# A change to a kernel

A Trainium2 kernel in Tile. Each change is traced through the code before it is run; then its result is given, and at the end why.

## The inputs

From the reference program:

~~~python
D_MODEL = 1024
BATCH = 1
SEQ = 2048
DEPTH = 1
MEM_LEN = 256
HEAD_DIM = 64
CHUNK = 128
A_GROUPS = 4
A_WIDTH = D_MODEL // 2
A_GROUP_W = A_WIDTH // A_GROUPS
SWA_HEADS = 4
SWA_KV_HEADS = 2
SWA_WIDTH = SWA_HEADS * HEAD_DIM
SWA_KV_WIDTH = SWA_KV_HEADS * HEAD_DIM
WINDOW = 128
MEM_HEADS = 4
MEM_WIDTH = MEM_HEADS * HEAD_DIM
MIX_WIDTH = A_WIDTH + SWA_WIDTH + MEM_WIDTH
IN_WIDTH = 2 * A_WIDTH + SWA_WIDTH + 2 * SWA_KV_WIDTH + MEM_WIDTH + MIX_WIDTH
N_BUCKETS = 32
MAX_DISTANCE = 128
EPS = 1e-6
NEG = -1e30
kernel_name = "hymba_gmlp_swa_sink_memxattn_layer"
_drawn_inputs = setup_inputs
def setup_inputs(seed: int = 0) -> dict:
    key = jax.random.key(seed)
    ks = jax.random.split(key, 16)
    f32 = jnp.float32
    x = jax.random.normal(ks[0], (BATCH, SEQ, D_MODEL), f32)
    mem = jax.random.normal(ks[1], (BATCH, MEM_LEN, D_MODEL), f32)
    pre_norm_g = 1.0 + 0.05 * jax.random.normal(ks[2], (DEPTH, D_MODEL), f32)
    post_norm_g = 1.0 + 0.05 * jax.random.normal(ks[3], (DEPTH, D_MODEL), f32)
    mem_norm_g = 1.0 + 0.05 * jax.random.normal(ks[4], (DEPTH, D_MODEL), f32)
    w_in = jax.random.normal(ks[5], (DEPTH, D_MODEL, IN_WIDTH), f32) * D_MODEL ** -0.5
    w_mem_kv = jax.random.normal(ks[6], (DEPTH, D_MODEL, 2 * MEM_WIDTH), f32) * D_MODEL ** -0.5
    v_norm_g = 1.0 + 0.05 * jax.random.normal(ks[7], (DEPTH, A_WIDTH), f32)
    v_norm_b = 0.02 * jax.random.normal(ks[8], (DEPTH, A_WIDTH), f32)
    w_spatial = jax.random.normal(ks[9], (DEPTH, A_GROUPS, CHUNK, CHUNK), f32) * CHUNK ** -0.5
    b_spatial = 1.0 + 0.1 * jax.random.normal(ks[10], (DEPTH, A_GROUPS, CHUNK), f32)
    attn_sinks = 0.5 * jax.random.normal(ks[11], (DEPTH, SWA_HEADS), f32)
    rel_bias = 0.5 * jax.random.normal(ks[12], (N_BUCKETS, SWA_HEADS), f32)
    w_out = jax.random.normal(ks[13], (DEPTH, MIX_WIDTH, D_MODEL), f32) * MIX_WIDTH ** -0.5
    return {"x": x, "mem": mem, "pre_norm_g": pre_norm_g, "post_norm_g": post_norm_g,
            "mem_norm_g": mem_norm_g, "w_in": w_in, "w_mem_kv": w_mem_kv,
            "v_norm_g": v_norm_g, "v_norm_b": v_norm_b, "w_spatial": w_spatial,
            "b_spatial": b_spatial, "attn_sinks": attn_sinks, "rel_bias": rel_bias,
            "w_out": w_out}
def setup_inputs(seed=0):
    import zlib
    import numpy as np
    out = dict(_drawn_inputs(seed))
    spreads = {}
    factors = {'mem_norm_g': 8.0,
     'v_norm_g': 16.544,
     'v_norm_b': 42.891,
     'attn_sinks': 64.0,
     'b_spatial': 5.411,
     'rel_bias': 8.0}
    for name, (base, spread) in spreads.items():
        noise = np.random.default_rng([zlib.crc32(name.encode()), seed]).standard_normal(out[name].shape)
        drawn = base * np.exp(spread * noise) if base else spread * noise
        out[name] = __import__('jax').numpy.asarray(drawn.astype(out[name].dtype))
    for name, factor in factors.items():
        out[name] = (out[name] * factor).astype(out[name].dtype)
    return out
~~~

## The kernel

This version passes the check below. Parts that the changes do not touch are left out, as marked.

~~~python
import math
from contextlib import ExitStack
import concourse.bass as bass
import concourse.tile as tile
from concourse import mybir
from concourse.masks import make_identity
from concourse._compat import with_exitstack
F32 = mybir.dt.float32
F32R = mybir.dt.float32r
AF = mybir.ActivationFunctionType
ALU = mybir.AluOpType
AX = mybir.AxisListType
P = 128
D = 1024
KC = D // P
SEQ = 2048
TS = 512
NT = SEQ // TS
# ... lines 19 to 26 stand in the diff
N_UNITS = 34
W_OPS = ("B11", "B21", "B22", "T1", "T2", "T3", "T4")
STORE_AFTER = 6
LATE = ((U_Z + 6, 0), (U_Z + 7, 0), (U_V, 1), (U_V + 1, 1), (U_V + 2, 1))
TURN_SLOT = 30
# ... lines 32 to 38 stand in the diff
          (22, (4,), "xk"), (25, (5,), "xk"), (28, (6,), "xk"), (31, (7,), "xk")))
MAKES = ((32, 33, 35, 36, 38, 39, 41, 42), (66, 68, 70, 72, 76, 79, 85, 88), (20, 22, 24, 26, 29, 31, 33, 35))
A_SLOTS = ((14, 5, 8, 13, 34, 8, 11),) + ((7, 5, 8, 13, 28, 7, 10),) * 3
H_AT = ((0, 1), (2, 3), (2, 3), (0, 1))
SPARE = 4
LAST_SEQ = (("T1", 0), ("B21", 0), ("T1", 1), ("B22", 0), ("B21", 1), ("T1", 2),
            ("B22", 1), ("B21", 2), ("T1", 3), ("B22", 2), ("B21", 3), ("B22", 3))
FIRST_OPS = ("B11", "T2", "T3", "T4")
SEQ_A = tuple((op, g) for op in FIRST_OPS for g in range(4)) + LAST_SEQ
# ... lines 48 to 54 stand in the diff
    tc: tile.TileContext,
    x: bass.AP,
    xT: bass.AP,
    mem: bass.AP,
    memT: bass.AP,
    wst: bass.AP,
    cols: bass.AP,
# ... lines 62 to 68 left out
):
# ... lines 70 to 75 left out
    sp = phase.enter_context(tc.tile_pool(name="sp", bufs=2))
    tiny = phase.enter_context(tc.tile_pool(name="tiny", bufs=2))
    ps_mm = ctx.enter_context(tc.tile_pool(name="ps_mm", bufs=4, space=PSUM))
    ps_t = ctx.enter_context(tc.tile_pool(name="ps_t", bufs=4, space=PSUM))
    dram = ctx.enter_context(tc.tile_pool(name="dram", bufs=1, space=bass.MemoryType.DRAM))
    ctx.enter_context(tc.manual_schedule(engines={mybir.EngineType.PE, mybir.EngineType.SP}))
    def f32(ap):
        return ap.bitcast(F32)
    aside = []
    def split(hi, lo, src, lo_engine=None, urgent=False):
        a = nc.scalar.copy(hi, src)
        b = (lo_engine or nc.vector).tensor_tensor(lo, src, f32(hi), ALU.subtract)
        if urgent:
            given["scalar"], given["vector"] = a, b
    given = {}
    def behind_given():
        edges = ExitStack()
        for ins in given.values():
            edges.enter_context(tc.issue_after(ins.ins))
        return edges
    order = []
    for t in range(NT):
# ... lines 98 to 108 left out
    def new_spare(half, raw=False):
        name = f"s4{'ab'[half]}"
        spare[half] = hp.tile([P, 2, D], F32 if raw else F32R, tag=name, name=name)
        return spare[half]
    def pair_of(w):
        return w.rearrange("p s n -> p (s n)").rearrange("p (i s n) -> p i s n", i=2, s=2)
    def at_slot(i, s, k):
        return hs[i][:, s, k] if i < 4 else spare[k // 2][:, s, k % 2 * TS : k % 2 * TS + TS]
    def h(t, s, k):
        return at_slot(H_AT[t][k // 4], s, k % 4)
    def quarter(i, n):
        return hs[i][:, :, 2 * n : 2 * n + 2, :].rearrange("p s k n -> p s (k n)")
    ring = [wp.tile([P, 2, D], F32R, name=f"ring{i}", bufs=1) for i in range(3)]
    spare_ring = new_spare(0)
    free = ring + [spare_ring]
    in_use = {}
    split_d = dram.tile([U_O, P, 2, D], F32, name="split_d")
# ... lines 126 to 131 stand in the diff
    ys2_d = dram.tile([4, P, TS], F32, name="ys2_d")
    made, stores = set(), []
    def raw_tile(name, shape=(P, D)):
        return wp.tile(list(shape), F32, tag="wraw", name=name, bufs=3)
    def piece_of(op, g, n=1):
        src, c = {"B11": (wst[U_U : U_U + 4], 0), "B21": (wst[U_U : U_U + 4], 1), "B22": (wst[U_Z : U_Z + 4], 1),
                  "T1": (tu_d, 0), "T4": (tu_d, 1), "T3": (tz_d, 0), "T2": (tz_d, 1)}[op]
        return src[g : g + n][:, :, c * 512 : c * 512 + 512].rearrange("u p n -> p u n")
    def load_unit(i):
# ... lines 141 to 153 left out
        for c in (slice(0, 512), slice(512, D)) if i == 0 else (slice(0, D),):
            nc.sync.dma_start(raws[i][:, c], wst[u][:, c])
            yield
    def split_unit(i):
# ... lines 158 to 163 left out
        raw = raws.pop(i)
        if u == "A":
            w = pair_of(w)
            with behind_given():
                split(w[:, :, 0], w[:, :, 1], raw, nc.vector)
            return
        for c in (slice(0, 512), slice(512, D)) if i == 0 else (slice(0, D),):
            if i == 0:
                split(w[:, 0, c], w[:, 1, c], raw[:, c])
                continue
            with behind_given() if (u, t) in LATE else ExitStack():
                split(w[:, 0, c], w[:, 1, c], raw[:, c], nc.vector)
# ... lines 176 to 199 left out
    def rms_rstd(ss, n, eps, name, tag=""):
        c = ss.shape[-1]
        a = tiny.tile([P, c], F32, tag=f"rs_a{c}", name=f"rsa_{name}")
        nc.vector.tensor_scalar(a, ss, 1.0 / n, eps, ALU.mult, ALU.add)
        r = tiny.tile([P, c], F32, tag=f"rs_r{c}{tag}", name=f"rsr_{name}")
        nc.gpsimd.tensor_tensor(r, a, mhalf[:, :c], ALU.pow)
        return r
# ... lines 207 to 216 left out
    hot_t = sp.tile([33, 383], F32, tag="xk", name="hot_t", bufs=2)
# ... lines 218 to 220 left out
    for _ in range(8):
        nc.tensor.matmul(warm, ident, ident, start=True, stop=True)
    g_pre, g_mem = colt[:, 0:8], colt[:, 8:16]
    def first_stats():
        ss = tiny.tile([P, 4], F32, tag="ss", name="ss_0")
        for i in range(4):
# ... lines 227 to 230 left out
            nc.scalar.activation(xs, xs, AF.Square, accum_out=ss[:, i : i + 1])
            if i < 3:
                yield
        yield rms_rstd(ss, D, EPS, "x0", "x")
    rstd_d = dram.tile([NT, TS], F32, name="rstd_d")
    def next_stats(t):
        r = {}
        parts = tiny.tile([P, 2, 4], F32, tag="ss2", name=f"ss2_{t}")
        def load(n):
            i, c = divmod(n, 2)
            r[n] = sp.tile([P, TS], F32, tag="xk", name=f"xs_{t}_{n}", bufs=2)
            rows = x[t * TS : (t + 1) * TS].rearrange("(p i) d -> p i d", i=4)
            nc.sync.dma_start(r[n], rows[:, i, c * 512 : c * 512 + 512])
        def square(n):
            i, c = divmod(n, 2)
            with behind_given():
                nc.scalar.activation(r[n], r[n], AF.Square, accum_out=parts[:, c, i : i + 1])
        def rstd():
            ss = tiny.tile([P, 4], F32, tag="ss", name=f"ss_{t}")
            nc.vector.tensor_tensor(ss, parts[:, 0], parts[:, 1], ALU.add)
            r["rstd"] = rms_rstd(ss, D, EPS, f"x{t}", "x")
        def to_dram():
            nc.sync.dma_start(rstd_d[t].rearrange("(p i) -> p i", i=4), r["rstd"])
        def from_dram():
            late["bcs", t] = sp.tile([P, TS], F32, tag="bcs", name=f"bcs_{t}", bufs=2)
            nc.sync.dma_start(late["bcs", t], rstd_d[t : t + 1].broadcast_to([P, TS]))
        for n, s in enumerate((0, 3, 7, 10, 14, 17, 21, 24)):
            yield s, lambda n=n: load(n)
            yield s + 6, lambda n=n: square(n)
        yield 31, rstd
        yield 33, to_dram
        yield 36, from_dram
    def along(rstd, t):
        bc = ps_t.tile([P, TS], F32, tag="t", name=f"bc_{t}")
        for i in range(4):
            nc.tensor.matmul(bc[:, i * P : (i + 1) * P], rstd[:, i : i + 1].broadcast_to([P, P]),
                             ident, start=True, stop=True)
        bcs = sp.tile([P, TS], F32, tag="bcs", name=f"bcs_{t}", bufs=2)
        nc.vector.tensor_copy(bcs, bc)
        return bcs
    def first_h(xk, k):
        g = g_pre[:, k : k + 1]
        hi = h(0, 0, k)
        if k == 0:
            nc.scalar.mul(hi[:, 0:256], xk[:, 0:256], g)
            nc.vector.tensor_scalar(hi[:, 256:TS], xk[:, 256:TS], g, None, ALU.mult)
        else:
            nc.scalar.mul(hi, xk, g)
        nc.vector.scalar_tensor_tensor(h(0, 1, k), xk, g, f32(hi), ALU.mult, ALU.subtract)
    raw_x = {}
    def load_x(t, ks, tag):
        if len(ks) == 1:
            raw_x[t, ks[0]] = sp.tile([P, TS], F32, tag=tag, name=f"xk_{t}_{ks[0]}", bufs=1 if tag == "oh" else 2)
            nc.sync.dma_start(raw_x[t, ks[0]], xT[t, ks[0]])
            return
        a = sp.tile([P, len(ks), TS], F32, tag=tag, name=f"xj_{t}_{ks[0]}", bufs=1)
        step = ks[1] - ks[0]
        nc.sync.dma_start(a, xT[t, ks[0] : ks[-1] + 1 : step].rearrange("k p n -> p k n"))
        for i, k in enumerate(ks):
            raw_x[t, k] = a[:, i]
# ... lines 291 to 299 stand in the diff
        n = 0
        for k in range(KC):
            for wi, hi in ((0, 0), (0, 1), (1, 0)):
                nc.tensor.matmul(ps, w[:, wi, k * P : (k + 1) * P], h(t, hi, k),
                                 start=(n == 0), stop=(n == 3 * KC - 1))
                n += 1
            if k % 2 and k < KC - 1:
                slot()
        if end:
            end()
        if t == 0 and scaled:
            sc = sp.tile([P, TS], F32, tag="a", name=f"sc_{tag}", bufs=3)
            nc.vector.tensor_tensor(sc, ps, late["bcs"], ALU.mult)
            ps = sc
        return ps
    wsp = cp.tile([P, 4, P], F32, name="wsp")
    bsp_t = sp.tile([P, 512], F32, tag="xk", name="bsp_t", bufs=2)
# ... lines 317 to 321 left out
    vec_d = dram.tile([4, 383], F32, name="vec_d")
    def load_constants():
# ... lines 324 to 327 left out
        nc.vector.tensor_scalar(g_v, colt[:, 16:20], 0.5, None, ALU.mult)
        nc.gpsimd.affine_select(wsp, wsp, [[0, 4], [1, P]], ALU.is_ge, 0.0, base=0, channel_multiplier=-1)
    def bias_constants():
        ad = ps_t.tile([P, 4, P], F32, tag="t", name="ad")
        nc.tensor.matmul(ad, ones, wsp, start=True, stop=True)
        for g in range(4):
            nc.vector.scalar_tensor_tensor(addend[:, g, :], ad[:, g, :], colt[:, 20 + g : 21 + g],
                                           bsp_t[:, g * P : (g + 1) * P], ALU.mult, ALU.add)
        nc.vector.tensor_scalar(addend, addend, 0.5, None, ALU.mult)
# ... lines 337 to 342 left out
    def bias_rows():
        src = bass.AP(tensor=vec_d.tensor, offset=vec_d.offset, ap=[[1, P], [383, 4], [1, 256]])
        late["rows"] = sp.tile([P, 4, 256], F32, tag="O", name="bias_rows", bufs=1)
        nc.sync.dma_start(late["rows"], src)
    def bias_turned():
        for i in range(2):
            hs = slice(2 * i, 2 * i + 2)
            bt = ps_t.tile([P, 2, 256], F32, tag="t", name=f"bt_{i}")
            nc.tensor.matmul(bt, turn, late["rows"][:, hs, :], start=True, stop=True)
# ... lines 352 to 354 left out
    def prep_memory():
        mts = []
        for i in range(2):
            mts.append(sp.tile([P, 4, MEM], F32, tag=f"S{2 + i}", name=f"mt_{i}", bufs=1))
            nc.sync.dma_start(mts[i], memT[:, 4 * i : 4 * i + 4, :])
        ssm = tiny.tile([P, 2], F32, tag="ssm", name="ssm", bufs=1)
        for i in range(2):
            ms = raw_tile(f"ms_{i}")
            nc.sync.dma_start(ms, mem[i * P : (i + 1) * P, :])
            nc.scalar.activation(ms, ms, AF.Square, accum_out=ssm[:, i : i + 1])
        late["rstd_mem"] = rms_rstd(ssm, D, EPS, "mem")
        yield
        mT = lambda s, k: h(1, s, k)[:, 0:MEM]
        for k in range(KC):
            g, src = g_mem[:, k : k + 1], mts[k // 4][:, k % 4, :]
            nc.scalar.mul(mT(0, k), src, g)
            nc.vector.scalar_tensor_tensor(mT(1, k), src, g, f32(mT(0, k)), ALU.mult, ALU.subtract)
            if k % 4 == 3:
                yield mT
    def memory_along():
        bc = ps_t.tile([P, MEM], F32, tag="t", name="bc_mem")
        for i in range(2):
            nc.tensor.matmul(bc[:, i * P : (i + 1) * P], late["rstd_mem"][:, i : i + 1].broadcast_to([P, P]),
                             ident, start=True, stop=True)
        late["bcs_mem"] = sp.tile([P, MEM], F32, tag="oh", name="bcs_mem", bufs=1)
        nc.scalar.mul(late["bcs_mem"], bc, SCALE)
    def project_memory(mT, slot):
        for u in range(4):
            w = weight_unit((U_MK if u < 2 else U_MV) + u % 2, 0)
            ps = ps_mm.tile([P, MEM], F32, tag="mm", name=f"gm_{u}")
            n = 0
            for k in range(KC):
                for wi, hi in ((0, 0), (0, 1), (1, 0)):
                    nc.tensor.matmul(ps, w[:, wi, k * P : (k + 1) * P], mT(hi, k),
                                     start=(n == 0), stop=(n == 3 * KC - 1))
                    n += 1
                if k % 4 == 3:
                    slot()
            if u == 3:
                turn_values(2)
            if u < 2:
                mks = sp.tile([P, MEM], F32, tag="e", name=f"mks_{u}", bufs=3)
                nc.vector.tensor_tensor(mks, ps, late["bcs_mem"], ALU.mult)
                for e in range(2):
                    h = 2 * u + e
                    src = mks[64 * e : 64 * e + 64, :]
                    split(MK[0:64, h, 0, :], MK[0:64, h, 1, :], src)
                    nc.scalar.copy(MK[64:128, h], f32(MK[0:64, h]))
            else:
                mvs = sp.tile([P, MEM], F32, tag="e", name=f"mvs_{u}", bufs=3)
                nc.scalar.copy(mvs, ps)
                late[u] = mvs
    def turn_values(u):
        tp = ps_mm.tile([P, 2, 2, 64], F32, tag="mm", name=f"mvt_{u}")
        for i in range(2):
            nc.tensor.transpose(tp[:, i].rearrange("p a b -> p (a b)"), late[u][:, i * P : (i + 1) * P], ident)
        hs = slice(2 * (u - 2), 2 * (u - 2) + 2)
        for i in range(2):
            r, hi = late["rstd_mem"][:, i : i + 1], MV[:, i, hs, 0, :]
            nc.scalar.mul(hi, tp[:, i], r)
            nc.vector.scalar_tensor_tensor(MV[:, i, hs, 1, :], tp[:, i], r, f32(hi), ALU.mult, ALU.subtract)
# ... lines 416 to 418 left out
    def split_heads(ps, tag, shape_tag):
        S = sp.tile([P, 2, TS], F32R, tag=shape_tag, name=f"S_{tag}", bufs=1)
        for e in range(2):
            src = ps[64 * e : 64 * e + 64, :]
            nc.scalar.copy(S[0:64, e, :], src)
            nc.vector.tensor_tensor(S[64:128, e, :], src, f32(S[0:64, e, :]), ALU.subtract)
        return S
    def queue_aside(scalar, vector):
        given["scalar"], given["vector"] = scalar, vector
# ... lines 428 to 435 left out
    def window_unit(t, c, S, O, done):
        tag = f"b{t}_{c}"
        first = t == 0 and c == 0
        scale = late["rstd_q"][:, c : c + 1] if t == 0 else SCALE
# ... lines 440 to 443 left out
        for kv in range(2):
            hs = slice(2 * kv, 2 * kv + 2)
            lg = ps_t.tile([P, 2, 256], F32, tag="t", name=f"l_{tag}_{kv}")
            for e in range(2):
                for s in range(2):
                    nc.tensor.matmul(lg[:, e, :], S[kv][:, e, c * P : (c + 1) * P],
                                     keys[t][:, kv, s, c * P : c * P + 256], start=(s == 0), stop=(s == 1))
            if first:
                nc.vector.scalar_tensor_tensor(Lc[:, hs, :P], lg[:, :, P:], scale, bias[:, hs, P:], ALU.mult, ALU.add)
                continue
            L = sp.tile([P, 2, 256], F32, tag="L", name=f"L_{tag}_{kv}", bufs=4)
            nc.vector.scalar_tensor_tensor(L, lg, scale, bias[:, hs, :], ALU.mult, ALU.add)
# ... lines 456 to 461 left out
        yield
# ... lines 463 to 467 left out
        split(own[:, 0], own[:, 1], tp, urgent=True)
# ... lines 469 to 474 left out
        yield
        o = ps_t.tile([P, 2, 256], F32, tag="t", name=f"o_{tag}")
        terms = [(w, s) for s in range(2) for w in ((1,) if first else (0, 1))]
        for kv in range(2):
            for n, (w, s) in enumerate(terms):
# ... lines 480 to 484 left out
        for e in range(2):
            nc.vector.tensor_tensor(O[64 * e : 64 * e + 64, :, c * P : (c + 1) * P],
                                    o[0:64, :, e * P : (e + 1) * P], oh[:, :, e * P : (e + 1) * P], ALU.add)
        done()
    pTs = {}
    def memory_unit(t, h, cc, S, O, done):
        tag = f"c{t}_{h}_{cc}"
        lg = ps_t.tile([P, 2, 256], F32, tag="t", name=f"l_{tag}")
        for e in range(2):
            q0 = (2 * cc + e) * P
            for s in range(2):
                nc.tensor.matmul(lg[:, e, :], S[:, h % 2, q0 : q0 + P], MK[:, h, s, :],
# ... lines 497 to 501 left out
        if t == 0:
            nc.vector.tensor_tensor(nm, nm, late["rstd"][:, 2 * cc : 2 * cc + 2], ALU.mult)
        for e in range(2):
            scale = late["rstd"][:, 2 * cc + e : 2 * cc + e + 1] if t == 0 else 1.0
            nc.scalar.activation(p[:, e, :], lg[:, e, :], AF.Exp, bias=nm[:, e : e + 1], scale=scale,
                                        accum_out=den[:, e : e + 1])
        normalise(p, den)
        yield
# ... lines 510 to 516 left out
        split(pT[:, 0, :, cc], pT[:, 1, :, cc], tp, urgent=True)
        yield
        if cc == 0:
            return
        o = ps_t.tile([P, TS], F32, tag="t", name=f"o_{tag}")
        for n, (s, j) in enumerate(((0, 0), (0, 1), (1, 0), (1, 1))):
            nc.tensor.matmul(o, MV[:, j, h].rearrange("p a b -> p (a b)"),
                             pT[:, s, j].rearrange("p a b -> p (a b)"), start=(n == 0), stop=(n == 3))
        oh = sp.tile([64, TS], F32, tag="oh", name=f"oh_{tag}", bufs=1)
        given["scalar"] = nc.scalar.copy(oh, o[64:128, :])
# ... lines 527 to 541 stand in the diff
    def silu2(ps, tag, out_tag, bufs):
        G = sp.tile([P, TS], F32, tag=out_tag, name=f"Z_{tag}", bufs=bufs)
        given["scalar"] = nc.scalar.activation(G, ps, AF.Tanh, scale=0.5)
        given["vector"] = nc.vector.scalar_tensor_tensor(G, G, 1.0, ps, ALU.add, ALU.mult)
        return G
    tick, stores_due = [0], []
    def store_later(dst, src, slots=STORE_AFTER):
# ... lines 549 to 553 left out
    def minus(out, a, b):
        nc.vector.tensor_tensor(out, a, b, ALU.subtract)
    def halves(f, *args):
        return [lambda half=half: f(*args, half) for half in range(2)]
    def weight_operands(j):
        r = {}
        places = ((lambda: quarter(0, 0), lambda: quarter(0, 1), lambda: quarter(1, 0), lambda: quarter(1, 1),
                   lambda: new_spare(0), lambda: new_spare(1), lambda: spare[0]),
# ... lines 562 to 565 left out
        def operand(op, raw):
            w = places[W_ORDER.index(op)]()
            with behind_given():
                for c in (slice(0, 512), slice(512, D)):
                    split(w[:, 0, c], w[:, 1, c], r[raw][:, c])
            store_later(wo_d[op][j], f32(w), 4)
        def difference(new, a, b, at):
            r[new] = r[at]
            for c in (slice(0, 512), slice(512, D)):
                nc.vector.tensor_tensor(r[new][:, c], r[a][:, c], r[b][:, c], ALU.subtract)
        work = [[lambda: operand("B11", "11"), lambda: difference("T1", "12", "11", "11")],
                [lambda: operand("T1", "T1")],
                [lambda: operand("B22", "22"), lambda: difference("T3", "22", "12", "12")],
                [lambda: operand("T3", "T3"), lambda: difference("T2", "22", "T1", "22")],
                [lambda: operand("T2", "T2")],
                [lambda: operand("B21", "21"), lambda: difference("T4", "21", "T2", "21")],
                [lambda: operand("T4", "T4")]]
        for block, s in zip(("11", "12", "22", "21"), ((-1, 0, 0, 16), (30, 30, 33, 56))[j]):
            yield s, lambda block=block: load(block)
        for s, fs in zip(WO_SLOTS[j], work):
            for f in fs:
                yield s, f
# ... lines 588 to 594 stand in the diff
                r["u"], r["z"] = (raw_tile(f"t{n}_{g}") for n in "uz")
            nc.sync.dma_start(r["u"], wst[U_U + g])
            nc.sync.dma_start(r["z"], wst[U_Z + g])
        def difference(into, i, a, ia, b, ib):
            c = [slice(512 * x, 512 * x + 512) for x in (i, ia, ib)]
            nc.vector.tensor_tensor(r[into][:, c[0]], r[a][:, c[1]], r[b][:, c[2]], ALU.subtract)
        def store():
            store_later(tu_d[g], r["u"], 2)
            store_later(tz_d[g], r["z"], 2)
        s = T_SLOTS[g][1]
        yield s, load
        for n, x in enumerate((("u", 0, "z", 0, "u", 0), ("z", 0, "z", 1, "z", 0),
                               ("z", 1, "z", 1, "u", 0), ("u", 1, "u", 1, "z", 1))):
            yield s + 6 + 2 * n, lambda x=x: difference(*x)
        yield s + 12, store
    def first_sums():
        def some(k, s, tags):
            r = {}
            def load():
# ... lines 614 to 617 left out
                else:
                    for i, block in enumerate(("11", "21", "22")):
                        r[block] = sp.tile([P, 2, TS], F32, tag=f"S{i + 1}", name=f"ya_{block}", bufs=1)
# ... lines 621 to 623 left out
            def combine(into, a, b):
                for half in range(2):
                    nc.vector.tensor_tensor(r[into][:, half], r[a][:, half], r[b][:, half], ALU.subtract)
            yield s, load
            yield s + 7, lambda: combine("11", "11", "21")
            yield s + 9, lambda: combine("22", "22", "11")
            yield s + 9, lambda: store_later(ys2_d[k : k + 2].rearrange("k p n -> p k n"), r["22"], 4)
        yield from some(0, -22, None)
        yield from some(2, -12, None)
    def mix(t, g, vg, a):
# ... lines 634 to 636 left out
        nc.vector.scalar_tensor_tensor(a.rearrange("p (a b) -> p a b", a=4), pg, g_v[:, g : g + 1],
                                       addend[:, g, None, :].broadcast_to([P, 4, P]), ALU.mult, ALU.add)
    def set_a(p):
        t0, t1 = 2 * p, 2 * p + 1
        (a, b), (c, d) = H_AT[t0], H_AT[t1]
        places = {"B11": a, "T2": SPARE, "T3": c, "T4": d, "T1": a, "B21": b, "B22": SPARE}
# ... lines 643 to 651 left out
        for n, (load_at, mix_at) in enumerate(MIX_SLOTS):
            t, g = (t1, t0)[n % 2], n // 2
            add_jobs(t1, [(load_at, lambda t=t, g=g: ahead(t, g)), (mix_at, lambda t=t, g=g: spatial(t, g))])
        def product(n, banks, first, then):
# ... lines 656 to 660 left out
            for k in range(4):
                for wi, hi in ((0, 0), (0, 1), (1, 0)):
                    nc.tensor.matmul(banks[g], w[:, wi, k * P : k * P + P], at_slot(places[op], hi, k),
                                     start=first and i == 0, stop=i == 11, skip_group_check=not first)
                    i += 1
                if k == 1:
                    slot()
            then(g, banks[g])
            slot()
        held = {}
        c1 = [sp.tile([P, 2, TS], F32, tag=f"S{i}", name=f"c1_{p}_{i}", bufs=1) for i in range(2)]
# ... lines 672 to 678 left out
        def keep_u3(g, bank):
            if g % 2 == 0:
                both = sp.tile([P, 2, TS], F32, tag=f"S{2 + g // 2}", name=f"u3_{p}_{g}", bufs=1)
# ... lines 682 to 684 left out
        def times(x, y):
            nc.vector.tensor_tensor(x, x, y, ALU.mult)
        def keep_u(g, bank):
# ... lines 688 to 690 left out
            if g < 2:
                U[g] = sp.tile([P, TS], F32, tag="ZB", name=f"U_{p}_{g}", bufs=2)
            gelu(bank, f"u{t1}_{g}", U[g])
        def added(x, bank):
            nc.vector.tensor_tensor(x, bank, x, ALU.add)
            return x
        def end_z1(g, bank):
            times(U[g], silu2(added(u3[g], bank), f"z{t1}_{g}", "G", 2))
            store_later(yd[t1, g], U[g], 6)
        def end_u0(g, bank):
            gelu(added(c1[g], bank), f"u{t0}_{g}", c1[g])
            times(c1[g], gate[t0, g])
        def end_z0(g, bank):
            times(c1[g], silu2(added(u2[:, g], bank), f"z{t0}_{g}", "G", 2))
# ... lines 705 to 712 left out
            op, g = SEQ_A[n]
            if op == "T1":
                Y[g] = ps_mm.tile([P, TS], F32, tag="mm", name=f"Y{g}_{p}")
            if op == "B21":
                Z[g] = ps_t.tile([P, TS], F32, tag="t", name=f"Z{g}_{p}")
            product(n, Z if op == "B21" else Y, op != "B22", lasts[op])
# ... lines 719 to 754 stand in the diff
    def y_operand(src, slot, s, tag):
        r = {}
        def load():
            r[0] = sp.tile([P, 4, TS], F32, tag=tag, name=f"yr_{slot}", bufs=1)
            nc.sync.dma_start(r[0], src.rearrange("k p n -> p k n"))
        def operand(k):
            split(at_slot(slot, 0, k), at_slot(slot, 1, k), r[0][:, k], nc.vector)
        yield s, load
        for k in range(4):
            yield s + 5 + k, lambda k=k: operand(k)
    jobs, stages, at = {}, {}, [0]
    def load_operand(op, i):
        for j in range(2):
            there = wo_d[op][j]
            if i == SPARE:
# ... lines 770 to 772 left out
    def add_jobs(t, pairs):
        for s, job in pairs:
            assert BASE[t] + s >= at[0], (t, s)
            jobs.setdefault(BASE[t] + s, []).append(job)
    def slot():
# ... lines 778 to 784 left out
    def attention(t, SB, SC, O, ZB):
# ... lines 786 to 789 left out
        def finish(name, k, z):
            for i in range(2):
                nc.vector.scalar_tensor_tensor(ZB[z + i], O[name][:, i, :], 0.5, ZB[z + i], ALU.mult, ALU.mult)
                store_later(yd[t, k + i], ZB[z + i], 4)
# ... lines 794 to 809 left out
        if t == 0:
            add_jobs(t, [(TURN_SLOT + 1, lambda: turn_values(3))])
    def next_h(t):
        add_jobs(t, ((NEXT_STATS[t] + s, job) for s, job in next_stats(t + 1)))
        for s, ks, tag in LOADS[t]:
            add_jobs(t, [(s, lambda ks=ks, tag=tag: load_x(t + 1, ks, tag))])
        for k in range(KC):
            add_jobs(t, [(MAKES[t][k], lambda k=k: make_h(t + 1, k))])
    for t in range(NT):
        if t + 1 < NT:
            next_h(t)
        for g in range(4):
# ... lines 822 to 831 stand in the diff
            for j in range(2):
                add_jobs(t, weight_operands(j))
        if t == 3:
            add_jobs(t, h_sums(1))
            add_jobs(t, y_operand(yd[0, 0:4], H_AT[3][0], 60, "pT"))
            add_jobs(t, y_operand(ys2_d, H_AT[2][0], 74, "pT"))
            add_jobs(t, [(62, lambda: load_operand("B11", H_AT[3][1])), (83, lambda: load_operand("T3", H_AT[2][1]))])
        vps = [ps_mm.tile([P, TS], F32, tag="mm", name=f"v_{t}_{i}") for i in range(4)]
        if t == 0:
            xj = []
            for j in range(4):
                xj.append(sp.tile([P, 2, TS], F32, tag=f"S{j}", name=f"xj_{j}", bufs=1))
                for n, _ in enumerate(load_unit(j)):
                    ks = slice(n, n + 1) if j == 0 else slice(0, 2)
                    nc.sync.dma_start(xj[j][:, ks], xT[t, 2 * j : 2 * j + 2][ks].rearrange("k p n -> p k n"))
# ... lines 847 to 850 left out
        for j in range(4):
            if t == 0:
                for kk in range(2):
                    first_h(xj[j][:, kk, :], 2 * j + kk)
            w = weight_unit(U_V + j, t)
            if t == 0 and j in (1, 2):
                late["rstd"] = next(stats)
            passes = [(hi, wi, kk) for hi, wi in ((0, 0), (1, 0), (0, 1)) for kk in range(2)]
# ... lines 859 to 862 left out
            for n, (i, hi, wi, kk) in enumerate(steps):
                nc.tensor.matmul(vps[i], h(t, hi, 2 * j + kk)[:, i * P : (i + 1) * P],
                                 w[:, wi, kk * 512 : (kk + 1) * 512],
                                 start=(j == 0 and (hi, wi, kk) == passes[0]),
                                 stop=(j == 3 and (hi, wi, kk) == passes[-1]))
                if n % 6 == 5:
                    slot()
            if t == 0 and j == 0:
                bias_vector()
            if t == 0 and j == 1:
                bias_rows()
            if t == 0 and j == 3:
                load_constants()
# ... lines 876 to 893 stand in the diff
                nc.scalar.activation(G[:, g * P : (g + 1) * P], G[:, g * P : (g + 1) * P], AF.Identity,
                                     bias=nb[:, g : g + 1], scale=rv[:, g : g + 1])
            nc.scalar.dma_start(vhat_d[t, i], G)
        KK = keys[t] = sp.tile([P, 2, 2, P + TS], F32R, tag="KK", name=f"KK_{t}", bufs=1)
        if t == 0:
            zero = sp.tile([P, 256], F32, tag="oh", name="zero", bufs=1)
            nc.vector.memset(zero, 0.0)
# ... lines 901 to 905 left out
        def rstd_along():
            if t == 0:
                late["bcs"] = along(late["rstd"], t)
                late["rstd_q"] = tiny.tile([P, 4], F32, tag="rstd_q", name="rstd_q", bufs=1)
                nc.vector.tensor_scalar(late["rstd_q"], late["rstd"], SCALE, None, ALU.mult)
        svs = group(weight_unit(U_SV, t), t, f"sv{t}", ps_t, end=rstd_along)
        if t > 0:
            ps, svs = svs, sp.tile([P, TS], F32, tag="e", name=f"svs_{t}", bufs=3)
            nc.scalar.copy(svs, ps)
        slot()
        ps = group(weight_unit(U_K, t), t, f"k{t}", ps_t)
        for kv in range(2):
            src = ps[64 * kv : 64 * kv + 64, :]
            split(KK[0:64, kv, 0, P:], KK[0:64, kv, 1, P:], src)
            nc.scalar.copy(KK[64:128, kv, :, P:], f32(KK[0:64, kv, :, P:]))
        if t < NT - 1:
            nc.gpsimd.tensor_copy(carry, f32(KK[:, :, :, TS:]))
        slot()
        def values():
# ... lines 925 to 927 left out
            split(SV[:, 1:5, :, 0, :], SV[:, 1:5, :, 1, :], tp)
        add_jobs(t, [(-2 if t == 0 else -4, values)])
        q0 = group(weight_unit(U_Q, t), t, f"q{t}_0", scaled=False)
        SB, SC, O, ZB = [split_heads(q0, f"q{t}_0", "S0")], [], {}, {}
        slot()
# ... lines 933 to 935 left out
        attention(t, SB, SC, O, ZB)
        def slotted(u, tag, scaled=True):
            return group(weight_unit(u, t), t, tag, scaled=scaled)
        SB.append(split_heads(slotted(U_Q + 1, f"q{t}_1", False), f"q{t}_1", "S1"))
        slot()
        for i in range(2):
            if t == 0:
                late["mT"] = next(prep)
            SC.append(split_heads(slotted(U_MQ + i, f"mq{t}_{i}", False), f"mq{t}_{i}", f"S{2 + i}"))
            slot()
        def gate_bc(i):
            ps = slotted(U_Z + 4 + i, f"z{t}_{4 + i}")
            ZB[i] = silu2(ps, f"z{t}_{4 + i}", *(("a", 3) if i > 1 else ("ZB", 2)))
            slot()
        gate_bc(0)
        gate_bc(1)
        if t == 0:
            memory_along()
            project_memory(late["mT"], slot)
# ... lines 955 to 974 left out
    def slot_rows(i):
        return lambda s, k: at_slot(i, s, k)
    ctx.enter_context(tc.manual_schedule(engines={getattr(mybir.EngineType, e) for e in ("PE", "SP", "DVE", "Activation", "Pool")}))
    lo, hi = slice(0, 512), slice(512, D)
    yraw, yops, held = {}, {}, {}
    PLACES = ({"11": 0, "12": 1, "21": 2, "22": 3, "S3": 4}, {"11": 1, "12": 0, "21": 2, "22": 3, "S1": 4})
# ... lines 981 to 984 left out
    def combine(new, a, op, b, p, half, into=None):
        ks = slice(2 * half, 2 * half + 2)
        if (new, p) not in yraw:
            yraw[new, p] = yraw[into, p] if into else p2.tile([P, 4, TS], F32, tag=f"y{PLACES[p][new]}", name=f"y{new}_{p}")
        nc.vector.tensor_tensor(yraw[new, p][:, ks], yraw[a, p][:, ks], yraw[b, p][:, ks], op)
# ... lines 990 to 992 left out
    def rounded(name, p, half):
        if half == 0:
            if p == 1 and name in ("12", "S4"):
# ... lines 996 to 1000 left out
    def rest(name, p, half):
        w = yops[name, p][half]
        nc.vector.tensor_tensor(w[:, 1], yraw[name, p][:, 2 * half : 2 * half + 2], f32(w[:, 0]), ALU.subtract)
    def squares(o, c, ss, col):
        junk = p2.tile([P, 512], F32, tag="junk", name="junk")
        nc.scalar.activation(junk, o[:, c], AF.Square, accum_out=ss[:, col : col + 1])
    def times_g(o, c):
        nc.vector.tensor_tensor(o[:, c], o[:, c], gpost_bc[:, c], ALU.mult)
# ... lines 1009 to 1022 left out
    def first_half(ss_of, p, m, col):
        s = ss_of[p][m][:, col : col + 1]
        nc.vector.tensor_scalar(s, s, 1.0 / D, EPS, ALU.mult, ALU.add)
    def row_scale(ss, col, t, m):
        a = tiny2.tile([P, 1], F32, tag="a1", name=f"a1_{t}_{m}", bufs=4)
        nc.vector.scalar_tensor_tensor(a, ss[:, col : col + 1], 1.0 / D, ss[:, 1 - col : 2 - col], ALU.mult, ALU.add)
# ... lines 1029 to 1031 left out
    def rows_end(o, t, m, c=slice(0, D)):
        xr = held["xr", t, m]
        held["out", t, m] = into = xr if t < 2 else o
        nc.vector.scalar_tensor_tensor(into[:, c], o[:, c], held["r", t, m], xr[:, c], ALU.mult, ALU.add)
# ... lines 1036 to 1044 left out
    def y_split(name, p, *steps):
        for n, s in enumerate(steps):
            at(s, rounded, name, p, n)
            at(s, rest, name, p, n)
    def y_sum(new, a, op, b, p, into, *steps):
        for n, s in enumerate(steps):
            at(s, combine, new, a, op, b, p, n, into)
    at(0, load_y, "12", 0)
    at(0, weights, "B21", SPARE)
# ... lines 1054 to 1061 left out
    y_sum("S3", "11", ALU.subtract, "21", 0, None, 6, 7)
    y_split("S3", 0, 9, 10)
    y_sum("S1", "21", ALU.add, "22", 0, "21", 9, 10)
    y_split("S1", 0, 12, 13)
    y_sum("S2", "22", ALU.subtract, "S3", 0, "S3", 11, 12)
    y_sum("S4", "12", ALU.subtract, "S2", 0, "12", 14, 15)
    y_split("22", 0, 16, 17)
    y_split("S4", 0, 20, 21)
# ... lines 1070 to 1076 left out
    y_sum("S1", "21", ALU.add, "22", 1, None, 24, 25)
    y_split("S1", 1, 28, 29)
    y_sum("S3", "11", ALU.subtract, "21", 1, "21", 30, 31)
    y_split("11", 1, 32, 33)
    y_sum("S2", "S1", ALU.subtract, "11", 1, "S1", 32, 33)
    y_split("S2", 1, 36, 37)
    y_sum("S4", "12", ALU.subtract, "S2", 1, "S2", 38, 39)
    y_split("S3", 1, 40, 41)
    y_split("S4", 1, 42, 43)
# ... lines 1086 to 1112 left out
    def product(a, w, banks, first):
        for m in range(4):
# ... lines 1115 to 1120 left out
            yield m
    def y_rows(name, p):
        if p == 0 and name in ("11", "S2"):
            return slot_rows(0 if name == "11" else 2)
        if p == 1 and name in ("12", "S4"):
# ... lines 1126 to 1128 left out
    steps_of = ((("11", "B11"), ("S2", "T2"), ("12", "B21"), ("S3", "T3"), ("S1", "T1"), ("22", "T4"), ("S4", "B22")),
                (("22", "T4"), ("S1", "T1"), ("11", "B11"), ("S2", "T2"), ("S3", "T3"), ("S4", "B22"), ("12", "B21")))
    step, put_off = 0, []
    for p in range(2):
# ... lines 1133 to 1137 left out
        keep = {(0, "11"): (oa, lo), (0, "S2"): (oa, hi), (0, "S3"): (ob, hi),
                (1, "22"): (ob, lo), (1, "S1"): (ob, hi), (1, "11"): (oa, lo), (1, "S2"): (oa, hi)}
        ends = {(0, "12"): ((oa, sa, lo),), (0, "S1"): ((ob, sb, hi),), (0, "22"): ((ob, sb, lo),), (0, "S4"): ((oa, sa, hi),),
                (1, "S3"): ((ob, sb, hi), (ob, sb, lo)), (1, "S4"): ((oa, sa, hi),), (1, "12"): ((oa, sa, lo),)}
        X = Y = None
        for name, w in steps_of[p]:
            first = name in ("11", "12", "S1") or (p, name) == (1, "22")
            if name in ("12", "S1"):
# ... lines 1146 to 1148 left out
            banks = Y if name in ("12", "S1", "S4") else X
            for m in product(y_rows(name, p), B[w], banks, first):
# ... lines 1151 to 1155 left out
                scaled = []
                for os, ss, cs in ends.get((p, name), ()):
                    o = os[m]
                    if (p, name) == (0, "22"):
                        squares(c, slice(0, 512), ss[m], 0)
                        nc.vector.tensor_tensor(o[:, cs], c, gpost_bc[:, cs], ALU.mult)
                    else:
                        nc.vector.tensor_tensor(o[:, cs], c, o[:, cs], ALU.add)
                        squares(o, cs, ss[m], int(cs is hi))
                        scaled.append((o, cs))
                do_work(step, False)
                def scales(p=p, name=name, m=m, ta=ta, tb=tb, sa=sa, sb=sb, scaled=scaled):
                    if (p, name) == (1, "S3"):
                        first_half(ssb, 1, m, 1)
                    if (p, name) in ((0, "22"), (1, "S3")):
                        row_scale(sb[m], 0, tb, m)
                    elif (p, name) == (0, "S4"):
# ... lines 1173 to 1175 left out
                    for o, cs in scaled:
# ... lines 1177 to 1180 left out
                if (p, name) != (1, "S3"):
# ... lines 1182 to 1188 left out
_ORDER = ["x", "xT", "mem", "memT", "wst", "cols", "gpost", "wspT", "bsp", "sinks", "rel", "hot"]
# ... lines 1190 to 1249 left out
~~~

## The check

Each version is built for the chip and then run in the instruction-level simulator with its race detector on. The run must end, and the outputs must be finite and agree with the reference within bounds. A version can fail by a data race, a semaphore race, a deadlock, NaN or inf, wrong values, a read of memory that it has not written, or a refusal by the build. The simulator fills memory that was never written with NaN and refuses most reads of bytes that still belong to an earlier tile. Tile gives a tile its slot at its first write; tiles of one tag take their slots in the order in which the code first writes them, while other ready work may be reordered; a deadlock over slots is found when the kernel is built.

## Change 1, to the kernel above

~~~diff
--- before.py
+++ after.py
@@ -19,8 +19,6 @@
 MEM = 256
 EPS = 1e-6
 NEG = -1e30
-GELU_A = 0.044715
-GELU_C = math.sqrt(2.0 / math.pi)
 SCRATCH = 1024
 SCALE = 64 ** -0.5
 U_V, U_SV, U_K, U_Q, U_MQ, U_Z, U_U, U_O, U_MK, U_MV = 0, 4, 5, 6, 8, 10, 18, 22, 30, 32
@@ -32,7 +30,7 @@
 PRE = 28
 N_SLOTS = (36, 84, 28, 84)
 BASE = tuple(sum(N_SLOTS[:t]) + PRE * (t + 1) for t in range(NT))
-NEXT_STATS = (-8, 10, -23)
+NEXT_STATS = (-8, 18, -23)
 LOADS = (((24, (0,), "xk"), (25, (1,), "xk"), (30, (2, 3), "S0"), (30, (4, 5), "S1"), (35, (6,), "xk"), (36, (7,), "xk")),
          ((60, (0, 1, 2, 3), "pT"), (61, (4,), "oh"), (61, (5,), "bcs"), (62, (6,), "xk"), (63, (7,), "xk")),
          ((4, (0,), "xk"), (9, (1,), "xk"), (17, (2,), "xk"), (19, (3,), "xk"),
@@ -48,7 +46,8 @@
 MIX_SLOTS = ((55, 60), (57, 62), (59, 64), (63, 68), (65, 70), (69, 74), (71, 76), (75, 80))
 W_ORDER = ("B11", "T1", "B22", "T3", "T2", "B21", "T4")
 WO_SLOTS = ((5, 8, 11, 14, 17, 20, 29), (36, 42, 47, 53, 58, 64, 69))
-T_SLOTS = ((0, 14), (0, 33), (1, -17), (1, -12))
+T_SLOTS = ((0, 2), (0, 21), (1, -6), (1, 8))
+H_START = -14
 @with_exitstack
 def kernel_body(
     ctx: ExitStack,
@@ -126,6 +125,7 @@
     stored_at = {u: 1 if u < U_SV else 0 for u in range(U_O)}
     tu_d, tz_d = (dram.tile([4, P, D], F32, name=f"t{n}_d") for n in "uz")
     hsum_d = [{n: dram.tile([4, P, TS], F32, name=f"hd_{n}_{p}") for n in ("S1", "S3", "S4")} for p in range(2)]
+    hraw_d = [dram.tile([KC, P, TS], F32, name=f"hraw_{t}") if t else None for t in range(NT)]
     vhat_d = dram.tile([NT, 4, P, TS], F32, name="vhat_d")
     wo_d = {op: dram.tile([2, P, 2, D], F32, name=f"wo_{op}") for op in W_OPS}
     yd = dram.tile([NT, KC, P, TS], F32, name="yd")
@@ -291,9 +291,10 @@
     def make_h(t, k):
         xk = raw_x.pop((t, k))
         with behind_given():
-            nc.vector.scalar_tensor_tensor(xk, xk, g_pre[:, k : k + 1], late["bcs", t] if t else late["bcs"],
+            nc.vector.scalar_tensor_tensor(xk, xk, g_pre[:, k : k + 1], late["bcs", t],
                                            ALU.mult, ALU.mult)
             split(h(t, 0, k), h(t, 1, k), xk)
+            nc.scalar.dma_start(hraw_d[t][k], xk)
     late = {}
     def group(w, t, tag, pool=None, scaled=True, end=None):
         ps = (pool or ps_mm).tile([P, TS], F32, tag="t" if pool else "mm", name=f"g_{tag}")
@@ -527,15 +528,6 @@
         r0 = 64 * (h % 2)
         given["vector"] = nc.vector.tensor_tensor(O()[r0 : r0 + 64, h // 2, :], o[0:64, :], oh, ALU.add)
         done()
-    def gelu2(ps, tag, G, bufs=None):
-        e = sp.tile([P, TS], F32, tag="e", name=f"e_{tag}", bufs=3)
-        nc.scalar.activation(e, ps, AF.Square, scale=math.sqrt(GELU_A))
-        nc.vector.scalar_tensor_tensor(e, e, 1.0, ps, ALU.add, ALU.mult)
-        given["scalar"] = nc.scalar.activation(e, e, AF.Tanh, scale=GELU_C)
-        if bufs:
-            G = sp.tile([P, TS], F32, tag=G, name=f"G_{tag}", bufs=bufs)
-        given["vector"] = nc.vector.scalar_tensor_tensor(G, e, 1.0, ps, ALU.add, ALU.mult)
-        return G
     def gelu(ps, tag, G, scale=1.0):
         given["scalar"] = nc.scalar.activation(G, ps, AF.Gelu_apprx_tanh, scale=scale)
         return G
@@ -588,7 +580,7 @@
     def weight_sums(g):
         r = {}
         def load():
-            if g in (0, 1, 3):
+            if g < 2:
                 both = new_spare(1, raw=True)
                 r["u"], r["z"] = both[:, 0], both[:, 1]
             else:
@@ -719,36 +711,44 @@
     def h_sums(p):
         (a, b), (c, d) = H_AT[2 * p], H_AT[2 * p + 1]
         r = {}
-        def whole(name, slot, k, tag, bufs, engine):
+        bcs, e, G, xk, ax = ("bcs", 2), ("e", 3), ("G", 2), ("xk", 2), ("a", 3)
+        def raw(name, k, tag, bufs):
+            t, kk = 2 * p + int(name[0]) - 1, 4 * (int(name[1]) - 1) + k
             r[name, k] = sp.tile([P, TS], F32, tag=tag, name=f"h{name}_{p}_{k}", bufs=bufs)
-            engine.tensor_tensor(r[name, k], f32(at_slot(slot, 0, k)), f32(at_slot(slot, 1, k)), ALU.add)
-        def combine(into, x, y, k, op, name, engine):
-            engine.tensor_tensor(r[into, k], r[x, k], r[y, k], op)
+            nc.sync.dma_start(r[name, k], xT[t, kk] if t == 0 else hraw_d[t][kk])
+        def scaled(name, slot, k):
+            x, kk = r[name, k], 4 * (int(name[1]) - 1) + k
+            with behind_given():
+                nc.vector.scalar_tensor_tensor(x, x, g_pre[:, kk : kk + 1], late["bcs"], ALU.mult, ALU.mult)
+                split(at_slot(slot, 0, k), at_slot(slot, 1, k), x)
+        def combine(into, x, y, k, op, name):
+            nc.vector.tensor_tensor(r[into, k], r[x, k], r[y, k], op)
             if name:
                 store_later(hsum_d[p][name][k], r[into, k], 2)
         def operand(name, slot, k):
             with behind_given():
                 split(at_slot(slot, 0, k), at_slot(slot, 1, k), r[name, k])
-        bcs, e, G, xk = ("bcs", 2), ("e", 3), ("G", 2), ("xk", 2)
+        homes = (((xk, xk, bcs, e), (e, e, ax, bcs), (xk, xk, G, G), (e, e, bcs, e)),
+                 ((xk, ax, e, bcs), (xk, ax, e, bcs), (G, ax, e, bcs), (G, e, e, bcs)))[p]
         for k in range(4):
-            s = (4, 2)[p] + 7 * k
-            third, fourth = (e, G) if p == 0 else ((xk, xk, G, G)[k], e)
-            yield s, lambda k=k: whole("22", d, k, *bcs, nc.vector)
-            yield s + 1, lambda k=k: whole("21", c, k, *e, nc.vector)
-            yield s + 2, lambda k=k: combine("22", "22", "21", k, ALU.add, "S1", nc.vector)
-            yield s + 3, lambda k=k, third=third: whole("11", a, k, *third, nc.vector)
-            yield s + 4, lambda k=k: combine("21", "11", "21", k, ALU.subtract, "S3", nc.vector)
-            yield s + 5, lambda k=k: combine("11", "22", "11", k, ALU.subtract, None, nc.vector)
-            yield s + 5, lambda k=k, fourth=fourth: whole("12", b, k, *fourth, nc.vector)
-            yield s + 6, lambda k=k: combine("12", "12", "11", k, ALU.subtract, "S4", nc.vector)
-            yield s + 7 if p == 0 else 25 + 2 * k, lambda k=k: operand("11", SPARE, k)
+            s = (H_START + 9 * k, 2 + 7 * k)[p]
+            for n, name in enumerate(("11", "12", "21", "22")):
+                yield s + n // 2, lambda k=k, n=n, name=name: raw(name, k, *homes[k][n])
+            if p == 0:
+                yield s + 5, lambda k=k: scaled("11", a, k)
+                yield s + 6, lambda k=k: scaled("12", b, k)
+            yield s + 6, lambda k=k: combine("22", "22", "21", k, ALU.add, "S1")
+            yield s + 7, lambda k=k: combine("21", "11", "21", k, ALU.subtract, "S3")
+            yield s + 8, lambda k=k: combine("11", "22", "11", k, ALU.subtract, None)
+            yield s + 8, lambda k=k: combine("12", "12", "11", k, ALU.subtract, "S4")
+            yield s + 9 if p == 0 else 25 + 2 * k, lambda k=k: operand("11", SPARE, k)
         def load(name, k, tag, bufs):
             r[name, k] = sp.tile([P, TS], F32, tag=tag, name=f"hr{name}_{p}_{k}", bufs=bufs)
             nc.sync.dma_start(r[name, k], hsum_d[p][name][k])
-        yield (10, 24)[p], lambda: (new_spare(0), new_spare(1))
+        yield (H_START + 8, 24)[p], lambda: (new_spare(0), new_spare(1))
         for name, slot, tags, s in (("S3", c, (bcs, e, bcs, e), (30, 32, 34, 36)),
                                     ("S1", a, (G, e, G, e), (40, 41, 43, 44)),
-                                    ("S4", SPARE, (xk, xk, bcs, xk), (45, 46, 48, 57))):
+                                    ("S4", SPARE, (xk, xk, bcs, xk), (49, 50, 51, 57))):
             for k in range(4):
                 yield s[k], lambda k=k, name=name, tags=tags: load(name, k, *tags[k])
                 yield s[k] + 6, lambda k=k, name=name, slot=slot: operand(name, slot, k)
@@ -822,10 +822,6 @@
             if T_SLOTS[g][0] == t:
                 add_jobs(t, weight_sums(g))
         if t == 1:
-            for k in range(4):
-                s = -24 + 4 * k
-                add_jobs(t, [(s, lambda k=k: load_x(0, (k, k + 4), f"S{k % 2}")), (s + 5, lambda k=k: make_h(0, k)),
-                             (s + 6, lambda k=k: make_h(0, k + 4))])
             add_jobs(t, h_sums(0))
         if t == 2:
             add_jobs(t, first_sums())
@@ -876,18 +872,15 @@
                 prep = prep_memory()
                 next(prep)
         for i in range(4):
-            if t % 2:
-                G = gelu2(vps[i], f"v{t}_{i}", ("G", "ZB")[i // 2], 2)
-            else:
-                G = sp.tile([P, TS], F32, tag=("G", "ZB")[i // 2], name=f"G_v{t}_{i}", bufs=2)
-                gelu(vps[i], f"v{t}_{i}", G, 1.0 if t else late["rstd"][:, i : i + 1])
+            G = sp.tile([P, TS], F32, tag=("G", "ZB")[i // 2], name=f"G_v{t}_{i}", bufs=2)
+            gelu(vps[i], f"v{t}_{i}", G, 1.0 if t else late["rstd"][:, i : i + 1])
             st = tiny.tile([P, 4, 6], F32, tag="st", name=f"st_{t}_{i}")
             mv = tiny.tile([P, 4, 2], F32, tag="mv", name=f"mv_{t}_{i}")
             for g in range(4):
                 nc.vector.bn_stats(st[:, g, :], G[:, g * P : (g + 1) * P])
             for g in range(4):
                 nc.vector.bn_aggr(mv[:, g, :], st[:, g, :])
-            rv = rms_rstd(mv[:, :, 1], 1, (4 if t % 2 else 1) * EPS, f"v{t}_{i}")
+            rv = rms_rstd(mv[:, :, 1], 1, EPS, f"v{t}_{i}")
             nb = tiny.tile([P, 4], F32, tag="nb", name=f"nb_{t}_{i}")
             nc.vector.scalar_tensor_tensor(nb, mv[:, :, 0], -1.0, rv, ALU.mult, ALU.mult)
             for g in range(4):
~~~

### Trace

1. Hunks in order.
- The GELU constants go.
- `NEXT_STATS[1]` goes from 10 to 18, which moves the `xk` loads.
- `T_SLOTS` moves and `H_START = -14` appears.
- `hraw_d` adds DRAM tiles of `[8, P, TS]` for t = 1..3.
- `make_h` drops its t = 0 case and adds `nc.scalar.dma_start(hraw_d[t][k], xk)`.
- `gelu2` goes.
- `weight_sums(3)` takes `wraw` tiles instead of spare half 1.
- `h_sums` reads its quarters from DRAM into `xk`, `a`, `e`, `bcs`, `G`; for p = 0 it also writes h slots 0 and 1.
- The old rebuild of h(0) through `S0`/`S1` goes.
- Odd v tiles use `gelu` with plain `EPS`.

2. Slot clock. `N_SLOTS = (36, 84, 28, 84)` and `PRE = 28` give BASE = 28, 92, 204, 260. The PRE part has 4·4 v slots, then sv, k and q0 at 3+1 each, which is 16+12 = 28. When t = 1 jobs are added, `at[0]` is 64. The earliest new job is 92-14 = 78, so the assert in `add_jobs` holds. `weight_sums(2)` starts at 86 and `weight_sums(0)` at 30, against 0 at that time.

3. Is everything in `hraw_d` written before it is read? For p = 0, `t = 2*p + int(name[0]) - 1` gives 0 for "11"/"12" (read from `xT`) and 1 for "21"/"22". `make_h(1, k)` runs at t = 0 slots 32 to 42, absolute 60 to 70. The first read is at 92-13 = 79. For p = 1, t is 2 or 3. `hraw_d[3]` is finished at 204+35 = 239, and the first read of it is at 260+3. `hraw_d[2]` ends at 92+88 = 180. All eight kk are written, and `hraw_d[0] = None` is never indexed. These are Tile DRAM tiles with tracked accesses, so the wait on the write's completion is generated even though ACT and SP issue on separate queues.

4. Is the stored value the right one? The DMA follows the in-place scaling, so it holds x·g·rstd. For t = 0, `scaled` applies `g_pre[:, kk]` and `late["bcs"]` with kk = k or 4+k. It writes `at_slot(a=0)` and `at_slot(b=1)`, the places of B11 and B21. The combines still give S1 = 22+21, S3 = 11-21, S2 = S1-11, S4 = 12-S2. "12" is scaled at s+6 and combined at s+8. "11" is split into SPARE at s+9, after it became S2.

5. Are slots 0 and 1 free at their first write, -14+5 = -9? h(0) is read by t = 0 groups, which end by -28. h(1) sits in slots 2 and 3, and memory also used those. The last scaling is at 13+6 = 19. The A products fill 28·2 = 56 of 84 slots and so start at 28. S2 is complete at 22 and T2 starts at 36.

6. `late["bcs"]` now lives until 19 instead of -6, in a tag of two buffers. The other buffer held `late["bcs", 1]` to -22. Then k = 0 "21" loads at -13, with its S3 store at -14+7+2 = -5. k = 1 "22" loads at -4 and stores at 3. k = 3 "21" loads at 14. One buffer carries them all in turn. Later uses are 30→36, 34→40, 51→57, `late["bcs",2]` at 18+36 = 54, and LOADS at 61. Never more than two are live.

7. Tag `e`, three buffers, p = 0. "22" of k = 0 runs -13 to -6. `svs_1` is filled about -9 and turned at -4. The k = 1 pair comes at -5, which makes exactly three. k = 3 takes three from 13 and 14, and they clear by 24. `normalise` and the attention scratch are partly left out, so their use of `e` is not visible.

8. Tag `xk`, two buffers. The k = 0 pair spans -14 to -4 and the k = 2 pair 4 to 14. Stats loads then run 18 to 42, with the last square at 48. S4 reloads were moved to 49 and 50, followed by 57. That closes the overlap the later stats would have made. S4 is split by 63, and B22 g = 0 is at 28+32+6 = 66.

9. Tag `a`, p = 1, three buffers. "12" occupies 2–12, 9–19 and 16–26. Gates 2 and 3 arrive near 23 and 27. At 23 one sum tile plus one gate is live; at most three. Tag `G`: k = 2 and 3 of p = 1 hold it to 29 and 31, and the S1 reload comes at 40. `e` in p = 1 peaks at three at 24.

10. `weight_sums`. g = 0 runs 2 to 16 in spare half 1, then g = 1 from 21 to 35; the new spare comes at 64-6+28-28 = 58 in t = 0 slots. g = 2 loads at -6 and stores at 6+2 = 8. g = 3 loads at 8 and wants two `wraw` of three. If the due store were issued after that load on the in-order SP stream, the z load could wait on a later store. The order inside `slot()` is left out, so this stays unsettled. g = 3 stores at 22, before T2 pieces are needed at 36.

11. Correction to step 10's last sum: the new spare at t = 1 slot -6 is absolute 86, which is t = 0 slot 58. It lies past 35, so half 1 is free. Half 0 is `spare_ring`, a weight ring member. The lines that retire it are left out. The spare is now wanted at -6 instead of 10. A late retirement would delay the split of "11" and hold `xk` at slot 4 on SP.

12. `gelu` for odd t. `gelu2` gave twice the GELU, which explains `4 * EPS`. The single form with `EPS` normalises alike. The function was already used for even t, reads PSUM and writes fp32 SBUF, both legal for ScalarE. No printed caller of `gelu2` or the constants remains.

13. The extra ACT DMA in `make_h` holds its source tiles (`xk`, `S0`, `S1`, `pT`, `oh` or `bcs` in `LOADS`) a little longer. It needs only the scaled tile, so it adds no dependence on a later SP load. DMA writes to HBM from SBUF, no PSUM. The in-place scaling of `x` before `split` is tracked by tile.

14. Weighing. Values, write-before-read and the visible buffer counts all close, several of them exactly full. The riskiest new access is the earlier spare write at -5; tile tracking makes it wait for the old readers, so any fault would be a hang rather than corruption. The other hang candidate is the tie at slot 8. Neither follows from the printed lines, so the forecast is a pass.

Verdict before the run: it passes the check (chance of passing: 75 in 100).

### Result

The version passed the check.

## Why change 1 passed

A near version deadlocked:

~~~text
DeadlockException: Deadlock detected!
Tile h22_0_0_1825 (needed by I-1826, InstDMACopy from kernel.py::729) is waiting for a slot of tag 'a' of pool 'sp' (bufs=3); all of that tag's slots are held by Z_z0_6_1157, Z_z0_7_1249, h21_0_0_1823.
If the tiles on a line above must be live at the same time, raise bufs= for their tag or give some of them another tag.
  line 1253, in kernel: with tile.TileContext(nc, schedule_with_timeline_sim=True) as tc:
~~~

From that version to this one (the hunks that bear on the fault; 6 others are left out):

~~~diff
--- before.py
+++ after.py
@@ -50,5 +48,5 @@
 WO_SLOTS = ((5, 8, 11, 14, 17, 20, 29), (36, 42, 47, 53, 58, 64, 69))
 T_SLOTS = ((0, 2), (0, 21), (1, -6), (1, 8))
-H_START = -3
+H_START = -14
 @with_exitstack
 def kernel_body(
@@ -740,8 +729,8 @@
             with behind_given():
                 split(at_slot(slot, 0, k), at_slot(slot, 1, k), r[name, k])
-        homes = (((xk, xk, ax, ax), (G, G, e, e), (bcs, e, ax, ax), (G, G, e, e)),
+        homes = (((xk, xk, bcs, e), (e, e, ax, bcs), (xk, xk, G, G), (e, e, bcs, e)),
                  ((xk, ax, e, bcs), (xk, ax, e, bcs), (G, ax, e, bcs), (G, e, e, bcs)))[p]
         for k in range(4):
-            s = (H_START, 2)[p] + 7 * k
+            s = (H_START + 9 * k, 2 + 7 * k)[p]
             for n, name in enumerate(("11", "12", "21", "22")):
                 yield s + n // 2, lambda k=k, n=n, name=name: raw(name, k, *homes[k][n])
~~~

The fragile place is tag `a` of pool `sp`, three buffers. `gate_bc` puts gate tiles 2 and 3 there, `Z_z0_6` and `Z_z0_7` at t = 0, and both can outlive t = 0. The passing `homes` gives p = 0 only one `a` tile: "21" of k = 1, loaded at -14+9+1 = -4. Two gates plus one make three, so that load fits even with both gates held.

The near version had `(xk, xk, ax, ax)` for k = 0 with `H_START = -3`, so "21" and "22" were both loaded at -2 into `a`. The message lists exactly that: `h22_0_0` waits while `Z_z0_6`, `Z_z0_7` and `h21_0_0` hold the slots. Two gates and two quarters are four tiles on three buffers.

SP is scheduled manually, so its order is kept. Likely the gates' release, through the `yd` stores that `finish` queues, lies behind the blocked load; the body of `store_later` is left out and the message names no store. `h21_0_0` cannot leave either, since its combines need "22".

The passing row moves k = 0's pair to `bcs` and `e`. The deciding rule comes from the message: a tile needs a free slot of its tag. No run of the move of `H_START` alone, with the old homes, is shown.

On a chip. No chip run of this version is shown, and a pass in the simulator leaves that open.

The trace in hindsight. The forecast was right. No step settled tag `a` for p = 0: step 9 counted it for p = 1 only, never beside `Z_z0_6` and `Z_z0_7`. Hence step 14's "the visible buffer counts all close" said more than had been counted: that count was missing; it is two gates plus one quarter, three of three. Step 9's "at most three" for p = 1 likewise leaves out the gates of t = 2, which could still be held while two "12" tiles overlap from 9 to 12; the printed lines do not settle that count. The other recounted numbers hold, among them 78, 79, -5, 54 and 66. Steps 6 to 8 close `bcs`, `e` and `xk`, the tags that hold k = 0 in this version, save the left-out users of `e`. Steps 7, 10 and 11 rest in part on left-out lines. The pass settles, for the build and simulator, the doubts about `wraw` at slot 8, the retirement of `spare_ring` and the hidden `e` scratch.

To carry over. When prefetch loads on an in-order queue borrow a shared tag, count that tag for every phase, including tiles carried over from the previous iteration, not only where its own iteration's users appear.
